# A change to a kernel

A Trainium2 kernel in raw Bass. Each change is traced through the code before it is run; then its result is given, and at the end why.

## The inputs

From the reference program:

~~~python
D_MODEL = 1024
BATCH = 1
SEQ = 512
DEPTH = 1
HEAD_DIM = 64
SCALE = HEAD_DIM ** -0.5
EPS = 1e-6
NEG = -1e30
DIL_PAIRS = ((128, 1), (512, 4), (2048, 16))
N_DIL_GROUPS = len(DIL_PAIRS)
HEADS_A = 8
WIDTH_A = N_DIL_GROUPS * HEADS_A * HEAD_DIM
OUT_A = HEADS_A * HEAD_DIM
ROT_DIM_A = HEAD_DIM // 4
THETA_PARTIAL = 500000.0
HEADS_B_Q = 8
HEADS_B_KV = 2
WIDTH_B_Q = HEADS_B_Q * HEAD_DIM
WIDTH_B_KV = HEADS_B_KV * HEAD_DIM
OUT_B = WIDTH_B_Q
Q_BLOCK = 128
GRID_W = 64
THETA_AXIAL = 10000.0
N_BRANCHES = 2
IN_COLS = 3 * WIDTH_A + WIDTH_B_Q + 2 * WIDTH_B_KV + N_BRANCHES * D_MODEL
N_EXPERTS = 32
TOP_K = 4
D_FF = 1024
SWIGLU_LIMIT = 7.0
SWIGLU_ALPHA = 1.702
EXPERT_BLOCK = 128
DEPTH_2 = 2
CHUNK = 64
NEG_INF = -1e30
N_BRANCH = 3
BR_WIDTH = 512
SGU_BLOCK = 128
SGU_GROUPS = 8
SGU_GROUP_DIM = BR_WIDTH // SGU_GROUPS
MLA_HEADS = 8
MLA_NOPE = 64
MLA_ROPE = 32
MLA_V = 64
MLA_QK = MLA_NOPE + MLA_ROPE
MLA_Q_RANK = 256
MLA_KV_RANK = 128
ROPE_BASE = 10000.0
def setup_inputs(seed=0):
    out = dict(first_inputs(seed))
    for name, value in second_inputs(seed + 1).items():
        if name != "x":
            out[name + "_2"] = value
    return out
def setup_inputs(seed=0):
    import zlib
    import numpy as np
    out = dict(_drawn_inputs(seed))
    spreads = {}
    factors = {'b_gate': 6.055,
     'kn_a': 4.745,
     'qn_b': 3.036,
     'b_gate_up': 3.193,
     'b_down': 3.562,
     'sgu_ln_b_2': 5.314,
     'mla_q_norm_g_2': 5.081,
     'mla_kv_norm_g_2': 3.425}
    for name, (base, spread) in spreads.items():
        noise = np.random.default_rng([zlib.crc32(name.encode()), seed]).standard_normal(out[name].shape)
        drawn = base * np.exp(spread * noise) if base else spread * noise
        out[name] = __import__('jax').numpy.asarray(drawn.astype(out[name].dtype))
    for name, factor in factors.items():
        out[name] = (out[name] * factor).astype(out[name].dtype)
    return out
~~~

## The kernel

This version passes the check below. Parts that the changes do not touch are left out, as marked.

~~~python
from contextlib import ExitStack
import numpy as np
import concourse.bass as bass
from concourse import mybir
P = 128
S = 512
TT = S // P
D = 1024
E = 64
EPS = 1e-6
NEG = -1e30
ATT_SCALE = E ** -0.5
DILATIONS = ((128, 1), (512, 4), (2048, 16))
GRID_W = 64
NE, TOPK = 32, 4
LIMIT, ALPHA = 7.0, 1.702
MAXBLK = S * TOPK // P + NE
MLA_SCALE = 96 ** -0.5
F32 = mybir.dt.float32
BF16 = mybir.dt.bfloat16
I32 = mybir.dt.int32
# ... lines 22 to 35 left out
WIDE = S + 2 * P
def window_masks():
# ... lines 38 to 40 left out
    cols = []
# ... lines 42 to 65 left out
class At(dict):
    def of(self, name):
        return self.get(name, 0)
    def step(self, by, times=1):
        for k, v in by.items():
            self[k] = self.of(k) + times * v
    def inside(self, i, by):
        c = At(self)
        for k, v in by.items():
            c[k] = self.of(k) + i * v
        return c
def build(nc, A, out):
    ctx = ExitStack()
    with ctx:
# ... lines 80 to 85 left out
        X, HT, W, CON = 0, 4096, 8192, 12288
# ... lines 87 to 92 left out
        GAINS = off
        off += 512
        MASKA = off
# ... lines 96 to 99 left out
        SC = off
        PTS = SC + 3072
        QST = PTS + 1536
        SM = QST + 1536
# ... lines 104 to 109 stand in the diff
            return AR[p0:p0 + p, o:o + a * b].rearrange("p (a b) -> p a b", a=a)
        def v3(o, a, b, c, p=P, p0=0):
            return AR[p0:p0 + p, o:o + a * b * c].rearrange("p (a b c) -> p a b c", a=a, b=b)
        def dyn(o, n, p=P, p0=0):
            return AR[p0:p0 + p, bass.ds(o, n)]
        ident = v(CO["ident"], P)
# ... lines 116 to 122 stand in the diff
                 "h2_out logit_mm top_rdy top_exp sel_rdy pos_mm addr_rdy list_in listed lists_in gathered gmat_rdy table_rdy "
                 "slot_in ch0 ch1 ch2 ch3 ch4 ch5 ch_free xt xt_free gu_rdy gu_out act_g sig_g act_rdy rows_out "
                 "y_rdy rsc_rdy tok_rdy scattered bdown_in comb0 comb1 comb2 comb3 fin_mm x_out "
                 "ws_in ws_rdy sgu_mm sgu_in ln_sd lat_ms lat_sd lat_rdy "
                 "bias_rows0 bias_rows1 seen post_ms post_sd "
# ... lines 128 to 134 stand in the diff
            return count + BASE
        def apart(eng, count):
            if not isinstance(count, int):
                eng.sem_inc(SEM["seen"])
        V, AC, G, PE = nc.vector, nc.scalar, nc.gpsimd, nc.tensor
        ENG = {"pe": PE, "act": AC, "dve": V, "pool": G}
        def fence(who, eng, c):
            ENG[who].drain().then_inc(SEM[who + "_done"], 1)
            for other in ("pe", "act", "dve", "pool"):
                if other != who:
                    eng.wait_ge(SEM[other + "_done"], c.of("fence") + 1)
                    apart(eng, c.of("fence") + 1)
            c["fence"] = c.of("fence") + 1
        def sp_after(sp, c):
            for other in ("pe", "act", "dve", "pool"):
# ... lines 150 to 157 stand in the diff
            def sp(self, sp, c):
                c["fence"] = c.of("fence") + 1
                if self.of_sp:
                    self.of_sp(sp, c)
                self.done(c)
            def pe(self, pe, c):
                fence("pe", pe, c)
                if self.of_pe:
                    self.of_pe(pe, c)
                self.done(c)
            def act(self, act, c):
                fence("act", act, c)
                if self.of_act:
                    self.of_act(act, c)
                self.done(c)
            def dve(self, dve, c):
                fence("dve", dve, c)
                if self.of_dve:
                    self.of_dve(dve, c)
                self.done(c)
            def pool(self, pool, c):
                fence("pool", pool, c)
                if self.of_pool:
                    self.of_pool(pool, c)
                self.done(c)
        def tr_pe(pe, c, k, ins):
            n = c.of("tr") + k
            pe.wait_ge(SEM["tr_free"], up(n - 3))
# ... lines 186 to 191 left out
            last.then_inc(SEM["tr"], 1)
        def tr_out(eng, who, c, k, dst, cnt, m=P):
# ... lines 194 to 201 left out
                V.tensor_copy(dst, src).then_inc(SEM["tr_free"], 1)
        def dense_sp(sp, c, k, src):
            T = c.of("T") + k
            for h in range(2):
                for dst, s_ in [src(h)]:
                    if h == 0:
                        sp.wait_ge(SEM["w0_free"], up(T))
                        apart(sp, T)
                    else:
                        sp.wait_ge(SEM["mm"], up(4 * T))
                        apart(sp, 4 * T)
                    sp.dma_start(dst, s_).then_inc(SEM["w0_in" if h == 0 else "w1_in"], 16)
        def dense_pe(pe, c, k, lhsT, kt, ncols, before=None, moving=None):
            T = c.of("T") + k
            for h in range(2):
                pe.wait_ge(SEM["w0_in" if h == 0 else "w1_in"], 16 * T + 16)
                apart(pe, 16 * T + 16)
                for tt in range(TT):
                    if h == 0:
                        pe.wait_ge(SEM["ev"], up(4 * T + tt - 3))
# ... lines 222 to 243 left out
        def rows(ap2d, kt, h, c0, ncols):
            src = ap2d.rearrange("(k p) n -> p k n", p=P)[:, h * (kt // 2):(h + 1) * (kt // 2), bass.ds(c0, ncols)]
# ... lines 246 to 264 stand in the diff
                    if tt + 1 < TT:
                        square(tt + 1)
                    act.wait_ge(SEM["norm_ms"], up(c.of("norm_ms") + tt + 1))
                    apart(act, c.of("norm_ms") + tt + 1)
                    AC.activation(sd[:, tt:tt + 1], ss[:, tt:tt + 1], ACT.Sqrt).then_inc(SEM["norm_sd"], 1)
# ... lines 270 to 273 left out
            def dve_(dve, c):
                def mean(tt):
                    dve.wait_ge(SEM["norm_sq"], up(c.of("norm_sq") + tt + 1))
                    apart(dve, c.of("norm_sq") + tt + 1)
                    m = ss[:, tt:tt + 1]
                    V.tensor_scalar(m, m, 1.0 / D, EPS, ALU.mult, ALU.add).then_inc(SEM["norm_ms"], 1)
                dve.wait_ge(SEM["grow_in"], 16 * c.of("grow") + 16)
                apart(dve, 16 * c.of("grow") + 16)
                mean(0)
                for tt in range(TT):
                    if tt + 1 < TT:
                        mean(tt + 1)
                    dve.wait_ge(SEM["norm_sd"], up(c.of("norm_sd") + tt + 1))
                    apart(dve, c.of("norm_sd") + tt + 1)
                    V.reciprocal(sd[:, tt:tt + 1], sd[:, tt:tt + 1])
                    V.drain()
# ... lines 290 to 302 stand in the diff
            w = nb * 2 * half
            cu = v(QST, nh * w).rearrange("p (h b) -> p h b", h=nh)
# ... lines 305 to 320 left out
        def qk_tile(k, cfg, prev):
            nh = cfg["nh"]
            def pe_(pe, c):
# ... lines 324 to 329 left out
            def act_(act, c):
# ... lines 331 to 344 left out
            def dve_(dve, c):
# ... lines 346 to 359 left out
                    V.tensor_tensor(st, st, cfg["gain"](c, k).unsqueeze(1).to_broadcast([P, nh, E]), ALU.mult)
# ... lines 361 to 368 left out
        w_in = A["w_in"]
# ... lines 370 to 379 left out
                "gain": lambda c, k: dyn(GAINS + (c.of("tile") + k) * E, E)}
# ... lines 381 to 383 left out
        cfgKB = {"nh": 2, "ncols": 256, "rope": RB, "cnt": 1,
# ... lines 385 to 387 left out
                 "gain": lambda c, k: v(GAINS + 7 * E, E)}
# ... lines 389 to 407 stand in the diff
                    qb[who](eng, c)
                    kb[who](eng, c)
                    if who == "pe":
                        for tt in range(TT):
                            eng.wait_ge(SEM["qk_ready"], up(c.of("qk_ready") + 28 + tt + 1))
                            apart(eng, c.of("qk_ready") + 28 + tt + 1)
                            tr_pe(eng, c, 28 + tt, cfgKB["ins"](tt))
                    if who == "act":
# ... lines 416 to 428 stand in the diff
            def v_pe(pe, c):
# ... lines 430 to 438 left out
            def v_dve(dve, c):
                dve.wait_ge(SEM["mask_in"], 32)
            return heads, Stage({"T": 3}, sp=v_sp, pe=v_pe, act=v_act, dve=v_dve)
        def attention(a):
            wide = a.get("wide")
            units = 4 * TT
            room = WIDE if wide else S
            tiles_of = [a["W"](i) // P for i in range(TT)]
            groups_of = [-(-2 * nt // 4) for nt in tiles_of]
            first_group = [sum(groups_of[x % TT] for x in range(u)) for u in range(units + 1)]
            KC = {"u": units, "g": first_group[units], "pairs": 4, "biased": 4 if a.get("sp") else 0}
            def prob(u, s):
                return SC + room * (2 * (u % 3) + s)
            def turn_at(u):
                return W + 2 * room * (u % 2)
            def score_bank(u, s):
                return 2 * s if wide else 2 * (u % 2) + s
            def stat(o, u, s, n=1):
                return v(SM + 128 + 8 * o + 2 * (u % 4) + s, n)
            def pe_(pe, c):
                def scores(u):
                    p, i = u // TT, u % TT
                    pe.wait_ge(SEM["sm"], up(c.of("u") + (u if wide else u - 1)))
# ... lines 462 to 467 left out
                def turn(u):
# ... lines 469 to 497 left out
            def act_(act, c):
# ... lines 499 to 519 left out
            def dve_(dve, c):
                def top(u):
# ... lines 522 to 533 left out
                    V.tensor_scalar(stat(0, u, 0, 2), stat(2, u, 0, 2), -a["scale"], None, ALU.mult).then_inc(SEM["sm"], 1)
# ... lines 535 to 543 left out
                def finish(p):
                    dve.wait_ge(SEM["pv"], up(c.of("u") + TT * (p + 1)))
                    a["finish"](p, PS[:, 6 + p % 2]).then_inc(SEM["o_done"], 1)
# ... lines 547 to 558 left out
        def attention_first():
            maskb = v(MASKA, MW // 2).bitcast(BF16)
            def scores(p, s, i):
# ... lines 562 to 565 left out
                return [(q_of(0), k_of(0, 0, S), 0, S), (q_of(1), k_of(1, i * P, P), S, P),
                        (q_of(2), k_of(2, i * P, P), S + P, P)]
            def value(p, s, i, q):
                g, tile = (0, q) if q < TT else (q - TT + 1, i)
                return v(VA + tile * 1536 + g * 512 + p * P + s * E, E)
            dilated = attention({"wide": True, "scale": ATT_SCALE, "W": lambda i: WIDE, "scores": scores, "value": value,
                                 "finish": lambda p, ps: V.tensor_copy(v(OA + p * 512, S), ps),
                                 "mask": lambda p, s, i: maskb[:, i * WIDE:(i + 1) * WIDE]})
            grouped = attention({"scale": ATT_SCALE, "W": lambda i: S,
                                 "scores": lambda p, s, i: [(v(QBT + p * 512 + i * P, P, E, E * s), v(KBT, S, E, E * s), 0, S)],
                                 "value": lambda p, s, i, q: v(VB + q * P + s * E, E),
                                 "finish": lambda p, ps: V.tensor_copy(v(OB + p * 512, S), ps),
                                 "mask": lambda p, s, i: v(CO["zeros"], S)})
            return dilated, grouped
        def transpose_stage(items, residues=False):
# ... lines 581 to 593 left out
            def pe_(pe, c):
                for k, tt, q, src, dst in units():
                    tr_pe(pe, c, k, [src[:, tt, (4 * q + a) * P:(4 * q + a + 1) * P] for a in range(4)])
            def dve_(dve, c):
                for k, tt, q, src, dst in units():
                    if k % 2 == 1:
                        dve.wait_ge(SEM["tr_free"], up(c.of("tr") + k))
                        apart(dve, c.of("tr") + k)
                        tr_out(dve, "dve", c, k, place(dst, q, tt), 4)
            def act2(act, c):
                for k, tt, q, src, dst in units():
                    if k % 2 == 0:
                        act.wait_ge(SEM["tr_free"], up(c.of("tr") + k))
# ... lines 607 to 609 left out
        def merge_stage(B, nbr, yT, w_branch, w_gate, gate_bias, gb_at):
            merged = v2(B + 4096 + (2048 if nbr == 3 else 0), TT, D)
            base = B + 4096 + (2048 if nbr == 3 else 0)
# ... lines 613 to 625 stand in the diff
                    c = c0.inside(n, KC)
                    for b in range(nbr):
                        dense_pe(pe, c, 2 * b, lambda kk, tt: yT[b][:, kk, tt * P:(tt + 1) * P], 4, 512)
                        dense_pe(pe, c, 2 * b + 1, lambda kk, tt: hT[:, kk, tt * P:(tt + 1) * P], 8, 512)
            def act_(act, c0):
                for n in range(0, 2):
                    c = c0.inside(n, KC)
                    for b in range(nbr):
                        for tt in range(TT):
                            act.wait_ge(SEM["mm"], up(unit(c, 2 * b, tt)))
                            apart(act, unit(c, 2 * b, tt))
                            act.wait_ge(SEM["applied"], up(c.of("sig") + (4 * b + tt - 3 if b else 0)))
                            apart(act, c.of("sig") + (4 * b + tt - 3 if b else 0))
                            AC.activation(v(PJ + 512 * tt, 512), PS[:, tt], ACT.Copy).then_inc(SEM["ev"], 1)
                        for tt in range(TT):
                            act.wait_ge(SEM["sig_in"], up(c.of("sig") + 4 * b + tt + 1))
# ... lines 642 to 644 left out
            def dve_(dve, c0):
                V.memset(v(base, 4096), 0.0)
                V.drain()
                dve.wait_ge(SEM["gb_in"], 16 * c0.of("gb") + 16)
                apart(dve, 16 * c0.of("gb") + 16)
                for n in range(0, 2):
                    c = c0.inside(n, KC)
                    for b in range(nbr):
# ... lines 653 to 658 left out
                        def apply(tt):
                            dve.wait_ge(SEM["sig_out"], up(c.of("sig") + 4 * b + tt + 1))
# ... lines 661 to 668 left out
                        for tt in range(TT):
                            logits(tt)
                            if tt:
# ... lines 672 to 690 stand in the diff
                    for tt in range(TT):
                        dve.wait_ge(SEM["mm"], up(unit(c, 0, tt)))
# ... lines 693 to 702 stand in the diff
        def router_stage():
            lg, mx, ix, e4, idxf = (v2(R, TT, NE), v2(R + 128, TT, 8), v2(R + 160, TT, 8),
# ... lines 705 to 709 left out
            Gm = v2(R + 1536, TT, NE)
            addrf = v(R + 1664, 16)
# ... lines 712 to 719 stand in the diff
                sp.dma_start(v(BT, 512), A["b_gate_up_T"]).then_inc(SEM["slot_in"], 16)
                sp.wait_ge(SEM["slot_in"], 64)
                sp.dma_start(LIST.rearrange("(p n) o -> p (n o)", p=P), sent).then_inc(SEM["list_in"], 16)
            def pe_(pe, c):
                pe.wait_ge(SEM["slot_in"], 64)
# ... lines 725 to 741 left out
            def act_(act, c):
# ... lines 743 to 746 left out
            def dve_(dve, c):
                dve.wait_ge(SEM["slot_in"], 64)
# ... lines 749 to 839 left out
            def pool_(pool, c):
                pool.wait_ge(SEM["addr_rdy"], up(1))
                pool.wait_ge(SEM["list_in"], 16)
                for a_ in range(16):
# ... lines 844 to 850 stand in the diff
        ch = [v2(BIG + 4096 * q, 8, 512) for q in range(4)] + [v2(BIG + 4096 * q, 4, D) for q in (4, 5)]
        def expert_stage():
# ... lines 853 to 860 left out
            HB = P // 2
            def nblocks(eng):
                return eng.value_load(v(NBLK, 1, 1).bitcast(I32), min_val=1, max_val=MAXBLK)
            def entry(eng, at, j, hi):
                return eng.value_load(AR[0:1, bass.ds(j + at, 1)].bitcast(I32), min_val=0, max_val=hi)
# ... lines 866 to 871 stand in the diff
                nb = nblocks(sp)
                with sp.Fori(0, nb) as j:
                    e = entry(sp, BE, j, NE - 1)
                    for q in range(6):
                        sp.wait_ge(SEM["ch_free"], up(6 * j + q + 1))
                        apart(sp, 6 * j + q + 1)
                        sp.dma_start(v(BIG + 4096 * q, 4096), A["w_experts"][bass.ds(e, 1), q].rearrange("o p n -> p (o n)")).then_inc(SEM[f"ch{q}"], 16)
            def pe_(pe, c):
# ... lines 880 to 883 left out
                def gather_T(n, free=0):
                    pe.wait_ge(SEM["gathered"], 16 * n)
# ... lines 886 to 952 left out
            def act_(act, c):
# ... lines 954 to 988 left out
            def dve_(dve, c):
# ... lines 990 to 996 left out
                with dve.Fori(0, nb) as j:
# ... lines 998 to 1005 left out
                    for h in range(2):
                        g, u, s_ = v2(GS_, 4, P), v2(US_, 4, P), v2(SG_, 4, P)
# ... lines 1008 to 1027 left out
            def pool_(pool, c):
# ... lines 1029 to 1068 left out
        def combine_stage():
            BD = W
            def sp_(sp, c):
                sp_after(sp, c)
                sp.dma_start(v(BD, D, NE), A["b_down"]).then_inc(SEM["bdown_in"], 16)
                for tt in range(TT):
                    sp.dma_start(v(BIG + 4096 * tt, 4096),
                                 YD[tt * 512:(tt + 1) * 512, :].rearrange("(p k) d -> p (k d)", k=4)).then_inc(
                                     SEM[f"comb{tt}"], 16)
            def pe_(pe, c):
# ... lines 1079 to 1084 left out
            def dve_(dve, c):
# ... lines 1086 to 1096 left out
        def output_stage():
            def sp_(sp, c):
                sp_after(sp, c)
                sp.dma_start(out.rearrange("b (u r) d -> u (b r) d", r=4), x3).then_inc(SEM["x_out"], 16)
                sp.wait_ge(SEM["x_out"], 16)
            return Stage({}, sp=sp_)
        YA, YB, YC = BIG, BIG + 2048, BIG + 4096
        def wl(name):
# ... lines 1105 to 1125 stand in the diff
                sp0(sp, c)
            def pe_(pe, c):
# ... lines 1128 to 1134 left out
            def act_(act, c):
# ... lines 1136 to 1156 left out
            def dve_(dve, c):
# ... lines 1158 to 1192 left out
                                    v(SM + 32 + 2 * q, 2).unsqueeze(2).to_broadcast([P, 2, 256]), ALU.add)
                V.drain()
# ... lines 1195 to 1204 stand in the diff
                sp_after(sp, c)
                sp.dma_start(v(LROW, 384), A["mla_norms"][bass.ds(c.of("layer"), 1)].rearrange("o w -> (o w)").partition_broadcast(P)).then_inc(
                    SEM["bdown_in"], 16)
                sp0(sp, c)
            def act_(act, c):
# ... lines 1210 to 1224 left out
                for tt in range(TT):
                    act.wait_ge(SEM["tr"], up(c.of("tr") + tt + 1))
# ... lines 1227 to 1229 left out
                    AC.activation(v(CKVT + tt * P, P), PS[:, 4 + tt, 256:384], ACT.Copy).then_inc(SEM["tr_free"], 1)
            def dve_(dve, c):
# ... lines 1232 to 1258 left out
            def pe_(pe, c):
                pe0(pe, c)
                for tt in range(TT):
# ... lines 1262 to 1268 stand in the diff
                    dense_sp(sp, c, n, lambda h: rows(uq(c), 2, h, n * 384, 384))
                for n in range(2):
# ... lines 1271 to 1298 left out
            raised = Stage({"T": 4}, sp=sp2, pe=pe2, act=act2, dve=dve2)
            def heads():
# ... lines 1301 to 1309 left out
            def copy3(who, par):
                def run(eng, c):
                    for k, tt, hq, src, dst in heads():
                        if k % 2 == par:
                            eng.wait_ge(SEM["tr_free"], up(c.of("tr") + k))
# ... lines 1315 to 1317 left out
            turned = Stage({"tr": 16}, pe=pe3, act=copy3("act", 0), dve=copy3("dve", 1))
            def W_(i):
                return P * (i + 1)
            def finish(p, ps):
                o = v(YB + p * 512, S)
                return V.tensor_tensor(o, ps, o, ALU.mult)
            return latents, raised, turned, attention({
                "scale": MLA_SCALE, "W": W_, "finish": finish,
                "scores": lambda p, s, i: [(v(MQT + s * 512 + p * 1024 + i * P, P, 96),
                                            v(MKT + s * 512 + p * 1024, W_(i), 96), 0, W_(i))],
                "value": lambda p, s, i, q: v(KV + q * 1280 + p * 320 + s * 160 + 96, E),
                "mask": lambda p, s, i: v(CO["chunk_mask"] + S - W_(i), W_(i))})
# ... lines 1330 to 1339 stand in the diff
                    for tt in range(TT):
                        act.wait_ge(SEM["mm"], up(unit(c, k, tt)))
# ... lines 1342 to 1347 left out
                            AC.activation(v(YC + 512 * tt, 512), PS[:, tt], ACT.Sigmoid).then_inc(SEM["ev"], 1)
            def dve_(dve, c):
# ... lines 1350 to 1356 stand in the diff
                return v(SC + 5120 + 256 * s, 256)
            def bias_at(p, s):
                return SC + 3072 + 1024 * (p % 2) + 512 * s
            def biases(pool, c0):
                for p in range(4):
                    if p > 1:
                        pool.wait_ge(SEM["sm"], up(c0.of("u") + 4 * (p - 1)))
                    for s in range(2):
                        pool.wait_ge(SEM[f"bias_rows{s}"], 16 * (c0.of("biased") + p) + 16)
# ... lines 1366 to 1372 left out
            def rows_of(sp, c0):
                sp_after(sp, c0)
                for p in range(4):
                    if p:
                        sp.wait_ge(SEM["biased"], up(c0.of("biased") + p))
                    for s in range(2):
                        src = A["rel_rows"][c0.of("layer") * 8 + 2 * p + s]
                        sp.dma_start(raw(s), src).then_inc(SEM[f"bias_rows{s}"], 16)
            def finish(p, ps):
                o = v(YC + p * 512, S)
                return V.tensor_tensor(o, ps, o, ALU.mult)
            return heads, attention({
                "scale": ATT_SCALE, "W": W_, "finish": finish, "pool": biases, "sp": rows_of,
                "scores": lambda p, s, i: [(v(CQK + p * 512 + i * P, P, E, E * s),
                                            v(CQK + 2048 + p * 512, W_(i), E, E * s), 0, W_(i))],
# ... lines 1388 to 1401 stand in the diff
                    for tt in range(TT):
# ... lines 1403 to 1407 left out
                        if n == 1:
                            act.wait_ge(SEM["post_ms"], up(c.of("post_ms") + tt + 1))
# ... lines 1410 to 1417 stand in the diff
                    apart(dve, unit(c, 1, tt))
                    V.tensor_tensor(s_, sq[:, tt:tt + 1], sq[:, 4 + tt:5 + tt], ALU.add)
                    V.drain()
                    V.tensor_scalar(s_, s_, 1.0 / D, EPS, ALU.mult, ALU.add).then_inc(SEM["post_ms"], 1)
                    dve.wait_ge(SEM["post_sd"], up(c.of("post_sd") + tt + 1))
# ... lines 1423 to 1434 stand in the diff
            BIG, 2, [v2(OA, 4, S), v2(OB, 4, S)], lambda c, b: A["w_proj_a"] if b == 0 else A["w_proj_b"],
            (lambda c: w_in, 5376), lambda c: A["b_gate"], BIG + 16384)
        out_1 = out_stage(mT, lambda c: A["w_out"])
        norm_ffn = norm_stage(lambda c: A["norm_ffn_g"], BIG, want_h2=True)
        route = router_stage()
        experts = expert_stage()
        combine = combine_stage()
        norm_pre = norm_stage(lambda c: A["pre_g_2"][bass.ds(c.of("layer"), 1)].rearrange("o w -> (o w)"), LB, natural=True)
        gating = sgu_stage()
        latents, raised, turn_latent, latent_attention = latent_stages()
        heads_2, chunk_attention = chunk_stages()
        YT = [v2(LB, 4, S), v2(YB, 4, S), v2(YC, 4, S)]
        turn_2 = transpose_stage([(v2(YA, TT, 512), YT[0], 4)])
        merge_2, turn_merged_2, mT2 = merge_stage(
            LB, 3, YT, lambda c, b: A["w_branch_2"][bass.ds(c.of("layer"), 1)].rearrange("o n c d -> (o n) c d")[b],
            (w2, 4512), lambda c: A["gate_b_2"][bass.ds(c.of("layer"), 1)].rearrange("o w -> (o w)"), SC)
        out_2 = out_post_stage(mT2, wl("w_out_2"), LB)
# ... lines 1452 to 1460 left out
        def _(sp):
            c = At()
            load.sp(sp, c)
# ... lines 1464 to 1472 stand in the diff
            route.sp(sp, c)
            experts.sp(sp, c)
            combine.sp(sp, c)
# ... lines 1476 to 1490 stand in the diff
            output.sp(sp, c)
# ... lines 1492 to 1649 left out
def kernel(**inputs):
# ... lines 1651 to 1654 left out
    A = {k: nc.dram_tensor(f"in_{k}", a.shape, mybir.dt.from_np(a.dtype), kind="ExternalInput").ap() for k, a in m.items()}
# ... lines 1656 to 1659 left out
~~~

## The check

Each version is built for the chip and then run in the instruction-level simulator with its race detector on. The run must end, and the outputs must be finite and agree with the reference within bounds. A version can fail by a data race, a semaphore race, a deadlock, NaN or inf, wrong values, a read of memory that it has not written, or a refusal by the build. The simulator fills memory that was never written with NaN and refuses most reads of bytes that still belong to an earlier tile. The race detector takes semaphore waits and drains, with what follows from them, as order. Queue order serves between TensorE's matmuls and transposes, except in the row-tile case below; on another engine it does not order a compute instruction's write after an earlier compute instruction's read, whatever the distance. It also counts as data races, when nothing orders them, two engines on one PSUM bank and 32-partition quadrant, reads included; two matmuls from different row tiles of one tiling mode into one bank and quadrant; and two Pool instructions in which different Q7 cores both read or both write the same 16 partitions, the cores being counted from each operand's start partition. A wait on an engine's compute instruction covers its earlier compute instructions. Most reads of SBUF or PSUM bytes last written under another tensor's name are refused, padding included.

## Change 1, to the kernel above

~~~diff
--- before.py
+++ after.py
@@ -104,6 +104,7 @@
         GROW = SM + 1024
         BIG = GROW + 1536
         LB = BIG + 6144
+        POST = MASKA
         def v(o, n, p=P, p0=0):
             return AR[p0:p0 + p, o:o + n]
         def v2(o, a, b, p=P, p0=0):
@@ -116,7 +117,7 @@
         x3 = v2(X, TT, D)
         hT = v2(HT, 8, S)
         Wh = [v2(W, 4, 512), v2(W + 2048, 4, 512)]
-        names = ("const_in mask_in grow_in norm_sq norm_ms norm_sd norm_h tr tr_free "
+        names = ("x0_in x1_in x2_in x3_in post_in const_in mask_in grow_in norm_sq norm_ms norm_sd norm_h tr tr_free "
                  "w0_in w1_in w0_free mm ev qk_ms qk_sd qk_ready "
                  "biased qk sm p_rdy normed pt_rdy pt_free pv o_done "
                  "gb_in sig_in sig_out applied "
@@ -128,7 +129,7 @@
                  "pe_done act_done dve_done pool_done").split()
         SEM = {n: ctx.enter_context(nc.semaphore(n)) for n in names}
         BASE = 16
-        FROM_ZERO = set("const_in mask_in grow_in w0_in w1_in h2_out gb_in list_in listed lists_in gathered slot_in ch0 ch1 ch2 "
+        FROM_ZERO = set("x0_in x1_in x2_in x3_in post_in const_in mask_in grow_in w0_in w1_in h2_out gb_in list_in listed lists_in gathered slot_in ch0 ch1 ch2 "
                         "ch3 ch4 ch5 scattered bdown_in comb0 comb1 comb2 comb3 x_out ws_in bias_rows0 "
                         "bias_rows1 seen pe_done act_done dve_done pool_done".split())
         def up(count):
@@ -150,8 +151,9 @@
                 sp.wait_ge(SEM[other + "_done"], c.of("fence"))
                 apart(sp, c.of("fence"))
         class Stage:
-            def __init__(self, counts, sp=None, pe=None, act=None, dve=None, pool=None):
+            def __init__(self, counts, sp=None, pe=None, act=None, dve=None, pool=None, lead=None):
                 self.counts = counts
+                self.lead = lead
                 self.of_sp, self.of_pe, self.of_act, self.of_dve, self.of_pool = sp, pe, act, dve, pool
             def done(self, c):
                 c.step(self.counts)
@@ -246,19 +248,19 @@
             return Wh[h][:, 0:kt // 2, 0:ncols], src
         def in_order(dst, tt):
             return dst.rearrange("p a (u r) -> p a r u", r=4)[:, :, tt]
-        def norm_stage(gain, HB, want_h2=False, natural=False):
+        def norm_stage(gain, HB, want_h2=False, natural=False, first=False):
             ss = v(SM, 4)
             sd = v(SM + 4, 4)
             hb = v2(HB, TT, D)
             def sp_(sp, c):
-                sp_after(sp, c)
-                sp.dma_start(v(GROW, D), gain(c).partition_broadcast(P)).then_inc(SEM["grow_in"], 16)
                 if want_h2:
                     sp.wait_ge(SEM["norm_h"], up(c.of("norm_h") + 4))
                     apart(sp, c.of("norm_h") + 4)
                     sp.dma_start(H2D.rearrange("(t p) d -> p t d", p=P), hb).then_inc(SEM["h2_out"], 16)
             def act_(act, c):
                 def square(tt):
+                    if first:
+                        act.wait_ge(SEM[f"x{tt}_in"], 16)
                     AC.activation(hb[:, tt], x3[:, tt], ACT.Square, accum_out=ss[:, tt:tt + 1]).then_inc(SEM["norm_sq"], 1)
                 square(0)
                 for tt in range(TT):
@@ -290,13 +292,17 @@
                     V.scalar_tensor_tensor(hb[:, tt], x3[:, tt], sd[:, tt:tt + 1], v(GROW, D),
                                            ALU.mult, ALU.mult).then_inc(SEM["norm_h"], 1)
             def pe_(pe, c):
+                if first:
+                    pe.wait_ge(SEM["const_in"], 16)
                 for tt in range(TT):
                     pe.wait_ge(SEM["norm_h"], up(c.of("norm_h") + tt + 1))
                     apart(pe, c.of("norm_h") + tt + 1)
                     for q in range(2):
                         tr_pe(pe, c, 2 * tt + q, [hb[:, tt, (4 * q + a) * P:(4 * q + a + 1) * P] for a in range(4)])
+            def lead(sp, c):
+                sp.dma_start(v(GROW, D), gain(c).partition_broadcast(P)).then_inc(SEM["grow_in"], 16)
             return Stage({"norm_sq": 4, "norm_ms": 4, "norm_sd": 4, "norm_h": 4, "grow": 1, "tr": 8},
-                  sp=sp_, act=act_, dve=dve_, pe=pe_)
+                  sp=sp_, act=act_, dve=dve_, pe=pe_, lead=lead)
         ST = [v(SC + 512 * tt, 512) for tt in range(TT)]
         SQ = [v(PTS + 512 * (tt % 2), 512) for tt in range(TT)]
         def rotate(dst, src, tc, ts, nh, nb, half, paired=False):
@@ -389,19 +395,22 @@
         QKC = {"tr": 4, "T": 1, "qk_ms": 4, "qk_sd": 4, "qk_ready": 4, "tile": 1}
         def constants():
             def sp_(sp, c):
-                sp.dma_start(x3, A["x"].rearrange("b (t p) d -> p (b t) d", p=P)).then_inc(SEM["const_in"], 16)
+                for tt in range(TT):
+                    sp.dma_start(x3[:, tt], A["x"][0, tt * P:(tt + 1) * P]).then_inc(SEM[f"x{tt}_in"], 16)
+                norm_mix.lead(sp, c)
                 sp.dma_start(v(CON, NCONST), A["consts"]).then_inc(SEM["const_in"], 16)
+                heads_1.lead(sp, c)
                 sp.dma_start(v(GAINS, 512), A["qk_gains"].partition_broadcast(P)).then_inc(SEM["const_in"], 16)
                 sp.dma_start(v(RVAL, 16).bitcast(I32), A["assignment"]).then_inc(SEM["mask_in"], 16)
                 sp.dma_start(v(MASKA, MW // 2).bitcast(BF16), A["masks"]).then_inc(SEM["mask_in"], 16)
-            def any_(eng, c):
-                eng.wait_ge(SEM["const_in"], 48)
-            return Stage({}, sp=sp_, pe=any_, act=any_, dve=any_, pool=any_)
+            return Stage({}, sp=sp_)
         def project_first():
             first, inner = qk_tile(0, cfgA, None), qk_tile(0, cfgA, cfgA)
             qb, kb = qk_tile(6, cfgQB, cfgA), qk_tile(7, cfgKB, cfgQB)
             def qk_program(who):
                 def run(eng, c):
+                    if who == "dve":
+                        eng.wait_ge(SEM["const_in"], 32)
                     first[who](eng, c)
                     for i in range(1, 6):
                         inner[who](eng, c.inside(i, QKC))
@@ -416,13 +425,15 @@
                         for tt in range(TT):
                             tr_out(eng, "act", c, 28 + tt, cfgKB["dst"](c, 7, tt), 1)
                 return run
+            def lead(sp, c):
+                dense_sp(sp, c, 0, lambda h: rows(w_in, 8, h, 0, 512))
             def sp_(sp, c):
-                for i in range(0, 6):
+                for i in range(1, 6):
                     dense_sp(sp, c.inside(i, QKC), 0, lambda h: rows(w_in, 8, h, i * 512, 512))
                 dense_sp(sp, c, 6, lambda h: rows(w_in, 8, h, 4608, 512))
                 dense_sp(sp, c, 7, lambda h: rows(w_in, 8, h, 5120, 256))
             heads = Stage({k: 8 * n for k, n in QKC.items()}, sp=sp_, pe=qk_program("pe"), act=qk_program("act"),
-                  dve=qk_program("dve"))
+                  dve=qk_program("dve"), lead=lead)
             def v_sp(sp, c):
                 for i in range(0, 3):
                     dense_sp(sp, c.inside(i, {"T": 1}), 0, lambda h: rows(w_in, 8, h, i * 512 + 3072, 512))
@@ -613,13 +624,16 @@
             PJ = base + 8192
             GS = PJ + 2048
             KC = {"T": 2 * nbr, "sig": 4 * nbr}
+            def lead(sp, c0):
+                dense_sp(sp, c0, 0, lambda h: rows(w_branch(c0, 0), 4, h, 0, 512))
             def sp_(sp, c0):
                 sp_after(sp, c0)
                 sp.dma_start(v(gb_at, nbr * D), gate_bias(c0).partition_broadcast(P)).then_inc(SEM["gb_in"], 16)
                 for n in range(0, 2):
                     c = c0.inside(n, KC)
                     for b in range(nbr):
-                        dense_sp(sp, c, 2 * b, lambda h: rows(w_branch(c0, b), 4, h, n * 512, 512))
+                        if n + b:
+                            dense_sp(sp, c, 2 * b, lambda h: rows(w_branch(c0, b), 4, h, n * 512, 512))
                         dense_sp(sp, c, 2 * b + 1, lambda h: rows(w_gate[0](c0), 8, h, n * 512 + w_gate[1] + b * D, 512))
             def pe_(pe, c0):
                 for n in range(0, 2):
@@ -672,19 +686,20 @@
                                 apply(tt - 1)
                         apply(TT - 1)
                         V.drain()
-            merge = Stage({"T": 4 * nbr, "sig": 8 * nbr, "gb": 1}, sp=sp_, pe=pe_, act=act_, dve=dve_)
+            merge = Stage({"T": 4 * nbr, "sig": 8 * nbr, "gb": 1}, sp=sp_, pe=pe_, act=act_, dve=dve_, lead=lead)
             turned = v2(base + 4096, 8, S)
             return merge, transpose_stage([(merged, turned, 8)], residues=nbr == 3), turned
         def out_products(mT, w_out):
+            def lead(sp, c0):
+                dense_sp(sp, c0, 0, lambda h: rows(w_out(c0), 8, h, 0, 512))
             def sp_(sp, c0):
-                for n in range(0, 2):
-                    dense_sp(sp, c0.inside(n, {"T": 1}), 0, lambda h: rows(w_out(c0), 8, h, n * 512, 512))
+                dense_sp(sp, c0, 1, lambda h: rows(w_out(c0), 8, h, 512, 512))
             def pe_(pe, c0):
                 for n in range(0, 2):
                     dense_pe(pe, c0.inside(n, {"T": 1}), 0, lambda kk, tt: mT[:, kk, tt * P:(tt + 1) * P], 8, 512)
-            return sp_, pe_
+            return lead, sp_, pe_
         def out_stage(mT, w_out):
-            sp_, pe_ = out_products(mT, w_out)
+            lead, sp_, pe_ = out_products(mT, w_out)
             def dve_(dve, c0):
                 for n in range(0, 2):
                     c = c0.inside(n, {"T": 1})
@@ -693,10 +708,10 @@
                         apart(dve, unit(c, 0, tt))
                         xs = dyn(X + tt * D + n * 512, 512)
                         V.tensor_tensor(xs, xs, PS[:, tt], ALU.add).then_inc(SEM["ev"], 1)
-            return Stage({"T": 2}, sp=sp_, pe=pe_, dve=dve_)
+            return Stage({"T": 2}, sp=sp_, pe=pe_, dve=dve_, lead=lead)
         R = SC
         GATES, GT, BT = R + 2560, R + 2624, R + 3200
-        WR = BIG + 8192
+        WR = R + 3712
         TAB = QST
         LISTS = TT * NE
         BE, BCOL, NBLK, FEW = SM + 64, SM + 128, SM + 192, SM + 256
@@ -712,8 +727,8 @@
             addr = v(R + 1696, 16).bitcast(I32)
             brow = v(R + 1728, NE)
             gates = v2(GATES, TT, 4)
-            sent = v(BIG + 12288, S * NE // P).bitcast(I32)
-            def sp_(sp, c):
+            sent = v(R + 3968, S * NE // P).bitcast(I32)
+            def lead(sp, c):
                 sp.dma_start(v2(WR, 8, NE), A["w_router"].rearrange("(k p) e -> p k e", p=P)).then_inc(SEM["slot_in"], 16)
                 sp.dma_start(brow, A["b_router"].partition_broadcast(P)).then_inc(SEM["slot_in"], 16)
                 sp.dma_start(sent, A["nobody"]).then_inc(SEM["slot_in"], 16)
@@ -844,7 +859,7 @@
                     G.indirect_dma_start(out=LIST, out_offset=bass.IndirectOffsetOnAxis(ap=addr.bitcast(U32)[:, a_:a_ + 1], axis=0),
                                          in_=v(RVAL, 16).bitcast(I32)[:, a_:a_ + 1], in_offset=None).then_inc(SEM["listed"], 16)
                 pool.wait_ge(SEM["listed"], 16 * 16)
-            return Stage({}, sp=sp_, pe=pe_, act=act_, dve=dve_, pool=pool_)
+            return Stage({}, pe=pe_, act=act_, dve=dve_, pool=pool_, lead=lead)
         XG, XT, AT_, Y_, GS_, US_, SG_ = HT, HT + 1024, HT + 2048, W, W + 1024, W + 1536, W + 2048
         GU_ = HT + 3072
         RSC, TOK, BCUR, ALLR, ALLT = W + 2561, W + 2562, W + 2564, W + 2592, W + 2592 + TT * NE
@@ -866,6 +881,7 @@
             def sp_(sp, c):
                 sp.wait_ge(SEM["listed"], 16 * 16)
                 sp_after(sp, c)
+                norm_pre.lead(sp, c)
                 sp.dma_start(lists.rearrange("p (b e) -> p b e", e=NE),
                              LIST.rearrange("(b p e) o -> p b (e o)", p=P, e=NE)).then_inc(SEM["lists_in"], 16)
                 sp.wait_ge(SEM["table_rdy"], up(1))
@@ -1105,21 +1121,28 @@
             return lambda c: A[name][bass.ds(c.of("layer"), 1)].rearrange("o a b -> (o a) b")
         w2 = wl("w_in_2")
         def dense_hT(k0, cols, across=()):
+            def lead(sp, c):
+                dense_sp(sp, c, k0, lambda h: rows(w2(c), 8, h, *cols[0]))
             def sp_(sp, c):
                 for k, (c0, n) in enumerate(cols):
-                    dense_sp(sp, c, k0 + k, lambda h: rows(w2(c), 8, h, c0, n))
+                    if k:
+                        dense_sp(sp, c, k0 + k, lambda h: rows(w2(c), 8, h, c0, n))
             def pe_(pe, c):
                 for k, (c0, n) in enumerate(cols):
                     dense_pe(pe, c, k0 + k, lambda kk, tt: hT[:, kk, tt * P:(tt + 1) * P], 8, n,
                              moving=(lambda kk: hT[:, kk]) if k in across else None)
-            return sp_, pe_
+            return lead, sp_, pe_
         def sgu_stage():
             U, Vv, Z, WS, SCR, ROW = (LB + o for o in (0, 2048, 4096, 6144, 7168, 9216))
-            sp0, pe0 = dense_hT(0, [(0, 512), (512, 512), (1024, 512)])
+            lead, sp0, pe0 = dense_hT(0, [(0, 512), (512, 512), (1024, 512)])
             st = v(SM, 16)
             def sp_(sp, c):
                 sp_after(sp, c)
                 l = c.of("layer")
+                sp.dma_start(v(POST, D), A["post_g_2"][bass.ds(l, 1)].rearrange("o w -> (o w)").partition_broadcast(P)).then_inc(
+                    SEM["post_in"], 16)
+                if l == 0:
+                    norm_pre.lead(sp, c.inside(1, {"layer": 1}))
                 sp.dma_start(v2(WS, 8, P), A["sgu_w_T"][bass.ds(l, 1)].rearrange("o s g t -> s (o g) t")).then_inc(SEM["ws_in"], 16)
                 sp.dma_start(v(ROW, 1024), A["sgu_ln"][bass.ds(l, 1)].rearrange("o w -> (o w)").partition_broadcast(P)).then_inc(SEM["ws_in"], 16)
                 sp.dma_start(v(SM + 32, 8), A["sgu_b_T"][bass.ds(l, 1)].rearrange("o t g -> t (o g)")).then_inc(SEM["ws_in"], 16)
@@ -1195,10 +1218,10 @@
                 for tt in range(TT):
                     ya = v(YA + 512 * tt, 512).rearrange("p (g c) -> p g c", g=8)
                     V.tensor_tensor(ya, ya, v3(SCR, 8, TT, E)[:, :, tt], ALU.mult)
-            return Stage({"T": 3}, sp=sp_, pe=pe_, act=act_, dve=dve_)
+            return Stage({"T": 3}, sp=sp_, pe=pe_, act=act_, dve=dve_, lead=lead)
         QM, KV, DN, CQT, CKVT, LROW, MQT, MKT = (LB + o for o in (0, 3072, 8192, 9856, 10880, 11392, 11776, 15872))
         def latent_stages():
-            sp0, pe0 = dense_hT(0, [(1536, 416), (1952, 512)], across=(1,))
+            lead, sp0, pe0 = dense_hT(0, [(1536, 416), (1952, 512)], across=(1,))
             st = v(SM, 8)
             dn = v2(DN, TT, 416)
             def sp_(sp, c):
@@ -1262,7 +1285,7 @@
                     pe.wait_ge(SEM["lat_rdy"], up(4 * c.of("layer") + tt + 1))
                     apart(pe, 4 * c.of("layer") + tt + 1)
                     tr_pe(pe, c, tt, [dn[:, tt, a * P:(a + 1) * P] for a in range(3)])
-            latents = Stage({"T": 2, "tr": 4}, sp=sp_, act=act_, dve=dve_, pe=pe_)
+            latents = Stage({"T": 2, "tr": 4}, sp=sp_, act=act_, dve=dve_, pe=pe_, lead=lead)
             uq, ukv = wl("mla_w_uq_2"), wl("mla_w_ukv_2")
             def sp2(sp, c):
                 for n in range(2):
@@ -1330,10 +1353,9 @@
         CQK, CV = LB, LB + 4096
         def chunk_stages():
             c0s = 1952 + 512
-            sp0, pe_ = dense_hT(0, [(c0s, 512), (c0s + 512, 512), (c0s + 1024, 512), (c0s + 1536, 512)],
+            lead, sp0, pe_ = dense_hT(0, [(c0s, 512), (c0s + 512, 512), (c0s + 1024, 512), (c0s + 1536, 512)],
                                 across=(0, 1, 3))
             def sp_(sp, c):
-                sp_after(sp, c)
                 sp0(sp, c)
             def act_(act, c):
                 for k in range(4):
@@ -1350,7 +1372,7 @@
                 dve.wait_ge(SEM["ev"], up(unit(c, 3, 3)))
                 apart(dve, unit(c, 3, 3))
                 V.tensor_tensor(v(YC, 2048), v(YC, 2048), v(SC, 2048), ALU.mult)
-            heads = Stage({"T": 4}, sp=sp_, pe=pe_, act=act_, dve=dve_)
+            heads = Stage({"T": 4}, sp=sp_, pe=pe_, act=act_, dve=dve_, lead=lead)
             def W_(i):
                 return P * (i + 1)
             def raw(s):
@@ -1388,14 +1410,11 @@
                 "value": lambda p, s, i, q: v(CV + q * 512 + p * P + s * E, E),
                 "mask": lambda p, s, i: v(bias_at(p, s) + S - W_(i), W_(i))})
         def out_post_stage(mT, w_out, YO):
-            products_sp, pe_ = out_products(mT, w_out)
+            lead, products_sp, pe_ = out_products(mT, w_out)
             st = v(SM, 4)
             sq = v(SM + 8, 8)
             yo = v2(YO, TT, D)
             def sp_(sp, c):
-                sp_after(sp, c)
-                sp.dma_start(v(GROW, D), A["post_g_2"][bass.ds(c.of("layer"), 1)].rearrange("o w -> (o w)").partition_broadcast(P)).then_inc(
-                    SEM["grow_in"], 16)
                 products_sp(sp, c)
             def act_(act, c):
                 for n in range(2):
@@ -1410,8 +1429,7 @@
                             apart(act, c.of("post_ms") + tt + 1)
                             AC.activation(st[:, tt:tt + 1], st[:, tt:tt + 1], ACT.Sqrt).then_inc(SEM["post_sd"], 1)
             def dve_(dve, c):
-                dve.wait_ge(SEM["grow_in"], 16 * c.of("grow") + 16)
-                apart(dve, 16 * c.of("grow") + 16)
+                dve.wait_ge(SEM["post_in"], 16 * c.of("layer") + 16)
                 for tt in range(TT):
                     s_ = st[:, tt:tt + 1]
                     dve.wait_ge(SEM["ev"], up(unit(c, 1, tt)))
@@ -1423,12 +1441,12 @@
                     apart(dve, c.of("post_sd") + tt + 1)
                     V.reciprocal(s_, s_)
                     V.drain()
-                    V.scalar_tensor_tensor(yo[:, tt], yo[:, tt], s_, v(GROW, D), ALU.mult, ALU.mult)
+                    V.scalar_tensor_tensor(yo[:, tt], yo[:, tt], s_, v(POST, D), ALU.mult, ALU.mult)
                     V.drain()
                     V.tensor_tensor(x3[:, tt], x3[:, tt], yo[:, tt], ALU.add)
-            return Stage({"T": 2, "grow": 1, "post_ms": 4, "post_sd": 4}, sp=sp_, pe=pe_, act=act_, dve=dve_)
+            return Stage({"T": 2, "post_ms": 4, "post_sd": 4}, sp=sp_, pe=pe_, act=act_, dve=dve_, lead=lead)
         load = constants()
-        norm_mix = norm_stage(lambda c: A["norm_mix_g"], BIG)
+        norm_mix = norm_stage(lambda c: A["norm_mix_g"], BIG, first=True)
         heads_1, values_1 = project_first()
         dilated, grouped = attention_first()
         merge_1, turn_merged_1, mT = merge_stage(
@@ -1464,9 +1482,13 @@
             norm_mix.sp(sp, c)
             heads_1.sp(sp, c)
             values_1.sp(sp, c)
+            merge_1.lead(sp, c)
             dilated.sp(sp, c)
             grouped.sp(sp, c)
             merge_1.sp(sp, c)
+            route.lead(sp, c)
+            norm_ffn.lead(sp, c)
+            out_1.lead(sp, c)
             turn_merged_1.sp(sp, c)
             out_1.sp(sp, c)
             norm_ffn.sp(sp, c)
@@ -1476,15 +1498,21 @@
             for layer in range(0, 2):
                 cl = c.inside(layer, per_layer)
                 norm_pre.sp(sp, cl)
+                sp_after(sp, cl)
+                gating.lead(sp, cl)
                 gating.sp(sp, cl)
+                latents.lead(sp, cl)
                 latents.sp(sp, cl)
                 raised.sp(sp, cl)
+                heads_2.lead(sp, cl)
                 turn_latent.sp(sp, cl)
                 latent_attention.sp(sp, cl)
                 heads_2.sp(sp, cl)
+                merge_2.lead(sp, cl)
                 chunk_attention.sp(sp, cl)
                 turn_2.sp(sp, cl)
                 merge_2.sp(sp, cl)
+                out_2.lead(sp, cl)
                 turn_merged_2.sp(sp, cl)
                 out_2.sp(sp, cl)
             c.step(per_layer, 2)
~~~

### Trace

1. The hunks, in order.
   - `POST = MASKA` aliases the mask area.
   - New semaphores `x0_in`..`x3_in` and `post_in`, all in `FROM_ZERO`.
   - `Stage` gains `lead`, a method outside the fence count.
   - The gain load of `norm_stage` moves to its `lead`. `first=True` adds waits on `x{tt}_in` (ACT) and `const_in` 16 (PE).
   - `constants` loads x in four DMAs, and its `any_` wait of 48 is removed. DVE waits for `const_in` 32 in `qk_program`.
   - `heads_1`, `merge`, `out_products`, `sgu`, `latents` and `chunk` each move their first weight load into a `lead`.
   - `WR` and `sent` move into `R`. The router loads become a lead.
   - `chunk_stages` loses its `sp_after`. The post gain moves from `GROW` to `POST` under `post_in`.
   - The SP program calls the leads early.

2. Split x load. `x3[:, tt]` is [128, 1024] and `A["x"][0, tt*P:(tt+1)*P]` is [128, 1024], so row t*128+p lands in partition p of slot t, as before. `act.wait_ge(SEM[f"x{tt}_in"], 16)` stands before the Square of tt = 0, 1, 2, 3. DVE reads `x3[:, tt]` in `scalar_tensor_tensor` after `norm_sd` of tt, which follows `norm_ms`, which follows `norm_sq` of that Square, so its order comes through ACT. Each semaphore has one DMA and one level, and x is covered.

3. The gain. `grow_in` gets 16 from `norm_mix.lead`, and DVE waits for `16 * grow + 16` = 16. The second increment, `norm_ffn.lead`, comes after the `sp_after` in `merge_1.sp`, which follows every engine's fence beyond `norm_mix`. It cannot fill the first count, nor overwrite `GROW` while it is being read.

4. Constants. SP issues, in order:
   - `sp.dma_start(v(CON, NCONST), A["consts"]).then_inc(SEM["const_in"], 16)`;
   - `heads_1.lead(sp, c)`;
   - `sp.dma_start(v(GAINS, 512), ...).then_inc(SEM["const_in"], 16)`.

   PE in `norm_mix` has `pe.wait_ge(SEM["const_in"], 16)` before its first transposes, which need `ident` from CON. Two DMAs of 16 raise `const_in`. Can both be in flight when PE waits for 16?

5. What stands between the two DMAs is `dense_sp` with T = 0: a wait on `w0_free` at `up(0)` and on `mm` at `up(0)`, both at the count's base. Neither names `const_in` or any reader of CON, and no matmul is needed to reach those levels. The gains DMA is therefore issued without the consts DMA having landed.

   The Trainium skill's page DMA: Bandwidth & Descriptors says that a completion is counted engine by engine, that DMAs of one issuing engine do not complete in FIFO order, and that with two in flight on one semaphore a wait for the first 16 may pass before the first has landed. So 16 can be eight from consts plus eight from gains, or all sixteen from the 512-column gains load. The old `eng.wait_ge(SEM["const_in"], 48)` was the sum of all three, so no mixture could meet it early. The new DVE wait of 32 is likewise the full sum and is sound. The PE wait of 16 is one that different increments can meet, and behind it PE may read `ident` while it is still being written. This is a semaphore race in the first stage.

6. `merge_1.lead` stands before `dilated.sp`. T matches, because attention steps only u, g, pairs and biased. It writes `Wh[0][:, 0:2]` = W..W+1024 and `Wh[1][:, 0:2]` = W+2048..W+3072. Does attention use W? `turn_at` returns `W + 2 * room * (u % 2)`. With room = 768 that gives bases W and W+1536, spans reaching W+3072. The instructions that use `turn_at` are in left-out lines, yet the name and the `prob` area (SC to SC+4608, over all of PTS) indicate that turned probabilities live there.

   The DMA waits only for `w0_free` and `mm` of the values stage, and the dilated stage's printed lines wait on no `w0_in`. Before, the `sp_after` in `merge_1.sp` kept this load behind attention. The likely result is a write-write data race in W, or merge weights overwritten by probabilities.

7. The same shape recurs. `heads_2.lead` loads full halves, W..W+4096, before `latent_attention`, whose `turn_at` spans W..W+2048. `merge_2.lead` does so before `chunk_attention`. Both come much later than step 5.

8. Router moves. `WR = R + 3712` takes 8 * 32 = 256 columns, to R+3968; `sent` takes 128, to R+4096. TAB = QST = SC+4608, so they fit below it. `BT`, 512 columns from R+3200, ends at R+3712. `route.lead` follows `merge_1.sp`, whose `sp_after` waits for the merge fences, so attention's SC accesses have ended. No overlap here.

9. `POST`. It needs 1024 columns at MASKA, and the masks hold `MW // 2` columns read by `dilated`. The write sits in the sgu stage after `sp_after`, well past the first program. In layer 1 the sgu fence follows `out_2` of layer 0, so the old reader has ended. `post_in` is 16 * layer + 16 with one DMA per layer, those DMAs ordered by that fence. The early `norm_pre.lead` for layer 1 is issued after the layer-0 sgu fences, past the layer-0 reads of `GROW`. How `per_layer` forms its `grow` count is left out.

10. `out_1.lead` and `out_2.lead` run while merge drains. Their `w0_free` and `mm` waits carry the T following merge, and the transposes print no use of W. `gating.lead` has a `sp_after` directly before it, so combine's `BD = W` is finished. These hold.

11. Weighing. Two faults stand. The PE wait for 16 on `const_in`, with two unordered DMAs feeding it, is wholly in printed lines and comes in the first compute stage. The preloads into W during attention rest partly on unseen uses of `turn_at` and come later. The forecast is that the check refuses this version, first for the semaphore race on `const_in`, with a data race in W as the next most likely report.

Verdict before the run: it fails with a semaphore race (chance of passing: 4 in 100).

### Result

The version failed with a semaphore race.

~~~text
SemaphoreRace: PE (I-572) waits for semaphore $105 const_in >= 16, which can be met by SP (I-57) (incremented it to 16) and also by SP (I-62) (incremented it to 32): on hardware the wait may pass after either.
~~~

## Trying a fix

Step 5 found it: PE's `const_in >= 16` (I-572) can be met by SP's I-57 or I-62, constants and gains. Gains need their own semaphore. Steps 6 and 7 found three preloads unordered with `turn_at` use of W; they need the following stage's fence.

~~~diff
--- before.py
+++ after.py
@@ -118,5 +118,5 @@
         hT = v2(HT, 8, S)
         Wh = [v2(W, 4, 512), v2(W + 2048, 4, 512)]
-        names = ("x0_in x1_in x2_in x3_in post_in const_in mask_in grow_in norm_sq norm_ms norm_sd norm_h tr tr_free "
+        names = ("x0_in x1_in x2_in x3_in post_in gains_in const_in mask_in grow_in norm_sq norm_ms norm_sd norm_h tr tr_free "
                  "w0_in w1_in w0_free mm ev qk_ms qk_sd qk_ready "
                  "biased qk sm p_rdy normed pt_rdy pt_free pv o_done "
@@ -130,5 +130,5 @@
         SEM = {n: ctx.enter_context(nc.semaphore(n)) for n in names}
         BASE = 16
-        FROM_ZERO = set("x0_in x1_in x2_in x3_in post_in const_in mask_in grow_in w0_in w1_in h2_out gb_in list_in listed lists_in gathered slot_in ch0 ch1 ch2 "
+        FROM_ZERO = set("x0_in x1_in x2_in x3_in post_in gains_in const_in mask_in grow_in w0_in w1_in h2_out gb_in list_in listed lists_in gathered slot_in ch0 ch1 ch2 "
                         "ch3 ch4 ch5 scattered bdown_in comb0 comb1 comb2 comb3 x_out ws_in bias_rows0 "
                         "bias_rows1 seen pe_done act_done dve_done pool_done".split())
@@ -401,5 +401,5 @@
                 sp.dma_start(v(CON, NCONST), A["consts"]).then_inc(SEM["const_in"], 16)
                 heads_1.lead(sp, c)
-                sp.dma_start(v(GAINS, 512), A["qk_gains"].partition_broadcast(P)).then_inc(SEM["const_in"], 16)
+                sp.dma_start(v(GAINS, 512), A["qk_gains"].partition_broadcast(P)).then_inc(SEM["gains_in"], 16)
                 sp.dma_start(v(RVAL, 16).bitcast(I32), A["assignment"]).then_inc(SEM["mask_in"], 16)
                 sp.dma_start(v(MASKA, MW // 2).bitcast(BF16), A["masks"]).then_inc(SEM["mask_in"], 16)
@@ -411,5 +411,6 @@
                 def run(eng, c):
                     if who == "dve":
-                        eng.wait_ge(SEM["const_in"], 32)
+                        eng.wait_ge(SEM["const_in"], 16)
+                        eng.wait_ge(SEM["gains_in"], 16)
                     first[who](eng, c)
                     for i in range(1, 6):
@@ -1483,7 +1484,8 @@
             heads_1.sp(sp, c)
             values_1.sp(sp, c)
-            merge_1.lead(sp, c)
             dilated.sp(sp, c)
             grouped.sp(sp, c)
+            sp_after(sp, c.inside(1, {"fence": 1}))
+            merge_1.lead(sp, c)
             merge_1.sp(sp, c)
             route.lead(sp, c)
@@ -1505,10 +1507,12 @@
                 latents.sp(sp, cl)
                 raised.sp(sp, cl)
-                heads_2.lead(sp, cl)
                 turn_latent.sp(sp, cl)
                 latent_attention.sp(sp, cl)
+                sp_after(sp, cl.inside(1, {"fence": 1}))
+                heads_2.lead(sp, cl)
                 heads_2.sp(sp, cl)
+                chunk_attention.sp(sp, cl)
+                sp_after(sp, cl.inside(1, {"fence": 1}))
                 merge_2.lead(sp, cl)
-                chunk_attention.sp(sp, cl)
                 turn_2.sp(sp, cl)
                 merge_2.sp(sp, cl)
~~~

PE's 16 now has one source, and DVE waits for both loads. Each moved lead waits for the next stage's fence, which every engine reaches without that load, so attention's uses of W have ended and no cycle forms. T is unchanged by attention. The remaining risk lies in left-out lines: the `grow` count in `per_layer`, readers of constants on other engines, and other uses of `GROW`, `MASKA` or SC. Chance of passing: 73 in 100.

The patched version passed the check.

The pass confirms that separate `const_in` and `gains_in` counts cure the race; the patched version was not run on a chip. The moves of `merge_1.lead`, `heads_2.lead` and `merge_2.lead` are unproven: no run tested them alone, and "unordered with `turn_at` use of W" guesses at left-out lines, where steps 6 and 7 gave likelihood. They give up the preloads' overlap with attention. A PE wait for 32 is another mend.

## Why change 1 failed

With two DMAs in flight on one semaphore, the first level may be met before the first load has landed: the message and the Trainium skill's page DMA: Bandwidth & Descriptors both rest on this. Before the change every engine waited for the sum of all three loads, which no subset reaches. On a chip PE could then transpose with an `ident` still being written, so the harm is real.

The trace in hindsight. The forecast of a semaphore race was right; steps 4 and 5 decided it. One detail of step 5 does not hold: the sixteen counts cannot all come from the gains load while the constants are still landing. Both loads span 128 partitions and so use all 16 DMA engines, and an engine's increment lands only after that engine's earlier writes. A mixture, such as eight counts from each load, can meet the wait early.

Step 6 rested on left-out lines for the use of `turn_at`. Its race in W is neither confirmed nor refuted: the message names only `const_in`, and the patched version passed with the three preloads moved behind attention. The same holds for step 7, where "does so" is loose: `merge_2.lead` loads four k-tiles, so it fills W..W+1024 and W+2048..W+3072, not full halves. Step 9 left the `grow` count of `per_layer` open; its lines are not printed, but the patched version ran to its end with that count as it was.

To carry over. When a full-sum wait on a semaphore shared by several DMAs is split into a lower wait, check every increment that the lower wait does not count. It is safe if it is ordered after the wait, or after the increments that the wait counts. If it is ordered after neither, the lower level does not show which load has landed.
